# A change to a kernel

A Trainium2 kernel in Tile. Each change is traced through the code before it is run; then its result is given, and at the end why.

## The inputs

From the reference program:

~~~python
D_MODEL = 1024
BATCH = 1
SEQ = 1024
DEPTH = 1
D_MIX = D_MODEL
HEAD_DIM = 64
D_ATTN = D_MIX // 2
N_Q_HEADS = D_ATTN // HEAD_DIM
N_KV_HEADS = 2
Q_PER_KV = N_Q_HEADS // N_KV_HEADS
WINDOW = 128
BLOCK = WINDOW
D_SSM = D_MIX - D_ATTN
SSM_GROUP = 16
N_SSM_GROUPS = D_SSM // SSM_GROUP
STATE = 64
D_KV = N_KV_HEADS * HEAD_DIM
D_IN = D_ATTN + 2 * D_KV + D_SSM
D_FF = ((8 * D_MODEL // 3 + 127) // 128) * 128
N_MOD = 9
EPS = 1e-6
kernel_name = "hybrid_swa_sinks_s5_macaron_sandwich_adaln"
~~~

The reference program's inputs, by name, type and shape:

~~~text
x: float32 [1, 1024, 1024]
c: float32 [1, 1024]
w_ada: float32 [1, 1024, 9216]
b_ada: float32 [1, 9216]
g_pre_ff1: float32 [1, 1024]
g_post_ff1: float32 [1, 1024]
w1_gate: float32 [1, 1024, 2816]
w1_up: float32 [1, 1024, 2816]
w1_down: float32 [1, 2816, 1024]
g_pre_mix: float32 [1, 1024]
g_post_mix: float32 [1, 1024]
w_in: float32 [1, 1024, 1280]
attn_sinks: float32 [1, 8]
ssm_a_re: float32 [1, 32, 64]
ssm_a_im: float32 [1, 32, 64]
ssm_log_step: float32 [1, 32]
ssm_b_re: float32 [1, 32, 64, 16]
ssm_b_im: float32 [1, 32, 64, 16]
ssm_c_re: float32 [1, 32, 16, 64]
ssm_c_im: float32 [1, 32, 16, 64]
ssm_d: float32 [1, 512]
ssm_w_glu: float32 [1, 512, 512]
ssm_b_glu: float32 [1, 512]
g_attn_out: float32 [1, 512]
g_ssm_out: float32 [1, 512]
w_out: float32 [1, 1024, 1024]
g_pre_ff2: float32 [1, 1024]
g_post_ff2: float32 [1, 1024]
w2_gate: float32 [1, 1024, 2816]
w2_up: float32 [1, 1024, 2816]
w2_down: float32 [1, 2816, 1024]
~~~

## The kernel

This version passes the check below. Parts that the changes do not touch are left out, as marked.

~~~python
from contextlib import ExitStack
import numpy as np
import concourse.bass as bass
import concourse.tile as tile
from concourse import mybir
from concourse.masks import make_identity
from concourse._compat import with_exitstack
F32 = mybir.dt.float32
F32R = mybir.dt.float32r
I32 = mybir.dt.int32
AF = mybir.ActivationFunctionType
ALU = mybir.AluOpType
MUL, ADD, SUB, MAX, MIN = ALU.mult, ALU.add, ALU.subtract, ALU.max, ALU.min
P = 128
D = 1024
NK = 8
NT = 8
FF = 2816
NF = FF // P
EPS = 1e-6
NH = 8
BIG = 12582912.0
NEG = -1.0e30
@with_exitstack
def tile_layer(ctx: ExitStack, tc: tile.TileContext, a: dict, out: bass.AP, stage: str = "all"):
    nc = tc.nc
    pe, act, dve, pool, sp = nc.tensor, nc.scalar, nc.vector, nc.gpsimd, nc.sync
    cp = ctx.enter_context(tc.tile_pool(name="consts", bufs=1))
    sb = ctx.enter_context(tc.tile_pool(name="slots", bufs=1))
    sm = ctx.enter_context(tc.tile_pool(name="small", bufs=4))
    ps = ctx.enter_context(tc.tile_pool(name="banks", bufs=1, space=bass.MemoryType.PSUM))
    dr = ctx.enter_context(tc.tile_pool(name="dram", bufs=1, space=bass.MemoryType.DRAM))
    uid = [0]
    def slot(tag, shape, dt=F32):
        uid[0] += 1
        return sb.tile([P] + list(shape), dt, tag=tag, name=f"{tag}_{uid[0]}")
    def bank(tag, shape=(512,)):
        uid[0] += 1
        return ps.tile([P] + list(shape), F32, tag=tag, name=f"{tag}_{uid[0]}")
    def small(n, name):
        uid[0] += 1
# ... lines 42 to 49 stand in the diff
    def names(c, *idx):
        return tuple(f"{c}{i}" for i in idx)
    def split(hi, lo, src, eng=dve):
        act.copy(hi, src)
        eng.tensor_tensor(lo, src, hi.bitcast(F32), op=SUB)
    def mm3(psum, wh, wl, xh, xl, first, last, goes_on=False):
        pe.matmul(psum, wh, xh, start=first, stop=False, skip_group_check=goes_on)
        pe.matmul(psum, wh, xl, start=False, stop=False, skip_group_check=goes_on)
        pe.matmul(psum, wl, xh, start=False, stop=last, skip_group_check=goes_on)
    last_of = {}
    def pinned(f, *args, hold=True):
        traced = nc.cur_bb.bb.instructions
        n = len(traced)
        r = f(*args)
        for i in list(traced[n:]):
            prev = last_of.get(i.engine)
            if prev is not None:
                tc.add_manual_dep(
                    i, prev.name, mybir.DependencyInfo(mybir.DependencyClass.NoSync, mybir.DependencyReason.DATA),
                    reason="pinned",
                )
            if hold:
                last_of[i.engine] = i
        return r
    tr_rot = Rot("b6", "b7")
    o_rot = Rot(*names("h", *range(8)))
    ident = cp.tile([P, P], F32, name="ident")
    make_identity(nc, ident)
    ones = cp.tile([P, 2], F32, name="ones")
# ... lines 79 to 81 left out
    gsc = cp.tile([P, 3, 8], F32, name="gsc")
    ggc = cp.tile([P, 3, 8], F32, name="ggc")
    r8 = cp.tile([P, 16], F32, name="r8")
    rstd_a, rstd_s, ss_a = (cp.tile([P, 8], F32, name=x) for x in ("rstd_a", "rstd_s", "ss_a"))
    sink = cp.tile([P, NH], F32, name="sink")
    rows = cp.tile([8, 3, P], F32, name="rows")
    def load_c(eng):
        crow = slot("c0", [D])
        tc.keep_in_program_order(eng.dma_start(crow, a["c"].partition_broadcast(P)))
        act.activation(crow, crow, AF.Silu)
        return crow
    crow1 = slot("a24", [D])[0:1]
    tc.keep_in_program_order(sp.dma_start(crow1, a["c"].rearrange("(a d) -> a d", a=1)))
    ones_row = slot("h7", [P])[0:1]
    pool.memset(ones_row, 1.0)
    crow = slot("c0", [D])
    b_ada = cols[:, 0:72]
    gains = cols[:, 72:120].rearrange("p (v k) -> p v k", v=6)
    g_attn, g_ssm, b_glu, d_col = (cols[:, 120 + 4 * i : 124 + 4 * i] for i in range(4))
    x_d = [a["x"], dr.tile([NT, P, D], F32, name="x1_d"), dr.tile([NT, P, D], F32, name="x2_d"), out]
    row_d = dr.tile([3, D], F32, name="row_d")
    e_d = dr.tile([4, P, 4, 2, P], F32, name="e_d")
    f_d = dr.tile([4, P, 2, 4, P], F32, name="f_d")
# ... lines 105 to 113 stand in the diff
        dve.scalar_tensor_tensor(y, s, 1.5, y, op0=ADD, op1=MUL)
        return y
    def rstd_of(ss, n, count):
        v = small(n, "rsv")
        dve.tensor_scalar(v, ss, 1.0 / count, EPS, op0=MUL, op1=ADD)
        return rsqrt(v, n)
    def row_rstd(src, junk):
        ss = small(1, "ss")
        act.activation(junk, src, AF.Square, accum_out=ss)
        return rstd_of(ss, 1, D)
# ... lines 124 to 132 left out
    def mod(v):
        return modc[:, 8 * v : 8 * v + 8]
# ... lines 135 to 140 left out
    def gate_store(n):
        pt = bank(tr_rot(), [P])
# ... lines 143 to 147 left out
    def load_row(n, tag):
        r = slot(tag, [D])
        sp.dma_start(r, row_d[n].partition_broadcast(P))
        return r
    def turned(xs, b, scale=None):
        pt = bank(tr_rot(), [4, P])
# ... lines 154 to 161 left out
    def to_hf(t, xs, hf, *ns, scale=None):
        for b, n in enumerate(ns):
            pt = turned(xs, b, scale)
            for kk in range(4):
                k = 4 * b + kk
                dst = hf[k][:, t * P : (t + 1) * P]
# ... lines 168 to 181 left out
    def to_mix(t, xs, stage, b, i):
        pt = turned(xs, b)
        for kk in range(4):
            k = 4 * b + kk
            dst, src = by_j(stage[k], 16 * i, 16), pt[:, kk, :].rearrange("p (j l) -> p j l", j=8)
            scale, shift = gsc[:, 1, k : k + 1], mod(3)[:, k : k + 1]
# ... lines 188 to 192 left out
        pt = bank(f"b{4 + k % 4}", [4, P])
# ... lines 194 to 196 left out
        dst = stage.rearrange("p (j t l) -> p t j l", j=8, t=4)
        src = pt.rearrange("p t (j l) -> p t j l", j=8)
        scale, shift = gsc[:, 1, k : k + 1], mod(3)[:, k : k + 1]
# ... lines 200 to 207 left out
    def epilogue(n, t, f, grow, x_tag, j_tag, g_tag, normed, eng=dve):
# ... lines 209 to 211 left out
        eng.tensor_tensor(g, f, grow, op=MUL)
# ... lines 213 to 217 left out
    def epilogue_four(n, f, grow, junks, x_tags, junk_tag, normed):
        halves = slice(0, 512), slice(512, D)
        ss = small(8, "ss4")
        X = {}
# ... lines 222 to 234 left out
        def add(t):
            dve.scalar_tensor_tensor(X[t], f[t], X["r"][:, t : t + 1], X[t], op0=MUL, op1=ADD)
            sp.dma_start(x_d[n + 1][t], X[t])
            if normed:
                act.activation(slot(junk_tag, [D]), X[t], AF.Square, accum_out=X["ss"][:, t : t + 1])
        def second_norm():
            X["r"] = rstd_of(X["ss"], 4, D)
        def scaled(t):
            act.activation(f[t], X[t], AF.Identity, scale=X["r"][:, t : t + 1])
# ... lines 244 to 248 left out
    def epilogue_half(n, t, f, grow, x_tag, j_tag, normed):
        xt, junk = slot(x_tag, [D]), slot(j_tag, [D])
        sp.dma_start(xt, x_d[n][t])
        halves = slice(0, 512), slice(512, D)
        ss = small(2, "ssh")
        lo, hi = halves
# ... lines 255 to 273 left out
    class Weights:
        ORDER = ("1", "5", "6", "2", "7", "3", "4")
        FIRST = ("1", "2", "5", "6", "7", "3", "4")
        def __init__(self, w, first_tags, eng):
            self.w, self.first_tags, self.eng = w, first_tags, eng
            self.seq = [(u, m) for m in self.FIRST for u in (2, 3)]
            self.seq += [(u, m) for u in range(4, NF) for m in self.ORDER]
            self.raw, self.state, self.ops, self.n = {}, {}, {}, 0
            self.src, self.summed = {}, set()
            self.r_rot = Rot(*names("r", 0, 1, 2, 3))
            self.w_rot = Rot(*names("w", 0, 1, 2, 3))
            self.t_rot = Rot("t0", "t1")
        def load(self, u, c):
            if u >= NF or (u, c) in self.raw:
                return
            r = slot(self.r_rot(), [2, 512])
            sp.dma_start(r, self.w[u // 2, u % 2, c])
            self.raw[u, c] = r
            self.state.setdefault(u, {})
        def load_halves(self, u, c, tags):
            self.raw[u, c] = [slot(t, [512]) for t in tags]
            for f, r in enumerate(self.raw[u, c]):
                sp.dma_start(r, self.w[u // 2, u % 2, c][:, f])
            self.state.setdefault(u, {})
        def first(self, c):
# ... lines 299 to 308 stand in the diff
            self.summed.add(n)
            u, m = self.seq[n]
            for i in range(2):
                self.load(u, i)
            r0, r1, st = self.raw[u, 0], self.raw[u, 1], self.state[u]
            b11, b12, b21, b22 = r0[:, 0], r0[:, 1], r1[:, 0], r1[:, 1]
            if m == "5":
                dve.tensor_tensor(b11, b12, b11, op=SUB)
            if m == "6":
                st["t2"] = slot(self.t_rot(), [512])
                dve.tensor_tensor(st["t2"], b22, b11, op=SUB)
            if m == "7":
                dve.tensor_tensor(b12, b22, b12, op=SUB)
            if m == "4":
                dve.tensor_tensor(st["t2"], b21, st["t2"], op=SUB)
            self.src[n] = {"1": b11, "6": st.get("t2"), "2": b21, "5": b11, "7": b12, "3": b22, "4": st.get("t2")}[m]
        def conv(self, upto):
            while self.n < min(upto, len(self.seq)):
                u, m = self.seq[self.n]
                self.sum(self.n)
                op = slot(self.w_rot(), [2, 512], F32R)
                split(op[:, 0], op[:, 1], self.src.pop(self.n))
                self.ops[u, m] = op
                self.n += 1
                if m == "4":
                    for i in range(2):
                        self.load(u + 2, i)
# ... lines 336 to 342 stand in the diff
        def q(self, r, c, k):
            return self.hf[4 * c + k][:, 512 * r : 512 * r + 512]
        def put(self, name, k, src):
            o = slot(self.slots[name][k], [2, 512], F32R)
            split(o[:, 0], o[:, 1], src, self.eng if name == "a12" and k % 2 else dve)
            self.A.setdefault(name, []).append(o)
        def block(self, r, c, k):
            self.put(f"a{r + 1}{c + 1}", k, self.q(r, c, k))
        def summed(self, name, ks, f):
            q = {"s1": lambda k: self.q(1, 1, k), "s2": lambda k: self.q(1, 1, k), "s3": lambda k: self.q(1, 0, k),
                 "s4": lambda k: self.q(0, 1, k)}[name]
            ops = []
            for k in ks:
                f(k)
                o = slot(self.slots[name][k], [2, 512], F32R)
                act.copy(o[:, 0], q(k))
                self.A.setdefault(name, []).append(o)
                ops.append((o, q(k)))
# ... lines 361 to 365 left out
        def s1(self, *ks):
            q = self.q
            self.summed("s1", ks, lambda k: dve.tensor_tensor(q(1, 1, k), q(1, 0, k), q(1, 1, k), op=ADD))
        def s2(self, *ks):
            q = self.q
            self.summed("s2", ks, lambda k: dve.tensor_tensor(q(1, 1, k), q(1, 1, k), q(0, 0, k), op=SUB))
        def s3(self, *ks):
            q = self.q
            self.summed("s3", ks, lambda k: dve.tensor_tensor(q(1, 0, k), q(0, 0, k), q(1, 0, k), op=SUB))
        def s4(self, *ks):
            q = self.q
            self.summed("s4", ks, lambda k: dve.tensor_tensor(q(0, 1, k), q(0, 1, k), q(1, 1, k), op=SUB))
        def s12(self):
            q = self.q
            for k in range(4):
                dve.tensor_tensor(q(1, 1, k), q(1, 0, k), q(1, 1, k), op=ADD)
                self.put("s1", k, q(1, 1, k))
                dve.tensor_tensor(q(1, 0, k), q(0, 0, k), q(1, 0, k), op=SUB)
            for k in range(4):
                dve.tensor_tensor(q(1, 1, k), q(1, 1, k), q(0, 0, k), op=SUB)
                self.put("s2", k, q(1, 1, k))
                dve.tensor_tensor(q(0, 1, k), q(0, 1, k), q(1, 1, k), op=SUB)
        def s34(self):
            for k in range(4):
                self.put("s3", k, self.q(1, 0, k))
            for k in range(4):
                self.put("s4", k, self.q(0, 1, k))
        def first_part(self, r, c, k, us):
            x = self.A[f"a{r + 1}{c + 1}"][k]
# ... lines 395 to 401 stand in the diff
            for k in range(4):
                self.first_part(r, c, k, (0, 1))
                if between:
                    between(k)
        def first_done(self, r):
            for f in range(2):
                s = slot(o_rot(), [512])
                act.activation(s, self.pb[r, 0, f], AF.Silu)
                dve.tensor_tensor(s, s, self.pb[r, 1, f], op=MUL)
# ... lines 411 to 475 stand in the diff
    BANK_OF = {"1": 0, "6": 0, "7": 0, "4": 0, "2": 4, "5": 4, "3": 4}
    def down(n, wd, then, hook, last):
        g_d = g_ds[n // 2]
        ns = len(PRODUCTS) * NH_F
        L, R, raw, ops, late_ops, last_raw, last_ops = {}, {}, {}, {}, {}, {}, {}
        raw_rots = [Rot(*names("a", 20, 21, 22, 23)), Rot(*names("a", 11, 12, 13, 14, 15, 27)), Rot(*names("h", *range(6)))]
        a_rot, w_rot, piece_rot = Rot(*names("r", 0, 1, 2, 3)), Rot(*names("w", 0, 1, 2, 3)), Rot("t0", "t1")
        last_rot = Rot("a27", "w0", "w1", "r1")
        t1s, pb = {}, {}
        pieces = [(t, c, min(4, NH_F - c)) for t in range(4) for c in range(0, NH_F, 4)]
        state = {"load": 0, "sum": 0, "conv": 0, "lload": 0, "lconv": 0}
        def upto(key, n_, most, f):
            while state[key] < min(n_, most):
                f(state[key])
                state[key] += 1
        def load(s):
# ... lines 492 to 505 left out
        def sums(s):
            m, i = PRODUCTS[s // NH_F], s % NH_F
            k = s - NH_F - LAG
            if 0 <= k < NH_F:
                dve.tensor_tensor(R[k][:, 0], R[k][:, 1], R[k][:, 0], op=SUB)
            if m == "6":
                dve.tensor_tensor(L[i][:, 0], L[i][:, 0], R[i][:, 0], op=ADD)
            elif m == "5":
                t1s[i] = slot(piece_rot(), [512])
                dve.tensor_tensor(t1s[i], R[i][:, 1], L[i][:, 0], op=SUB)
            elif m == "3":
                dve.tensor_tensor(L[i][:, 1], L[i][:, 1], L[i][:, 0], op=SUB)
        def conv(s):
            m, i = PRODUCTS[s // NH_F], s % NH_F
            upto("load", s + 1, ns, load)
            upto("sum", s + 1, ns, sums)
            src = t1s.pop(i) if m == "5" else {"1": L, "2": L, "6": L, "3": R, "7": R}[m][i][:, m in "23"]
            g = raw.pop(s)
            x, w = slot(a_rot(), [2, 512], F32R), slot(w_rot(), [2, 512], F32R)
            split(x[:, 0], x[:, 1], g)
            split(w[:, 0], w[:, 1], src)
            ops[s] = (x, w)
            upto("load", s + 7 if s > 3 else s + 5, ns, load)
# ... lines 529 to 541 left out
        lo, hi = slice(0, 512), slice(512, D)
        on_first, on_both = epilogue_four(
            n, f, lambda: grow, Rot("h6", "h7"), names("a", 11, 12, 13, 14), "a15", then is not None)
        for s in range(ns):
# ... lines 546 to 551 left out
            pbs = pb[BANK_OF[m]]
            for t in range(4):
                tk = slice(t * P, (t + 1) * P)
# ... lines 555 to 567 left out
            if s == 2 * NH_F:
                grow = load_row(n, "c0")
# ... lines 570 to 611 left out
    mb = Rot(*names("b", *range(8)))
    class Stream:
        def __init__(self, items, r_rot, ahead):
            self.items, self.r_rot, self.ahead = items, r_rot, ahead
            self.raw, self.ready, self.i = {}, {}, 0
        def load(self, upto):
            while self.i < min(upto, len(self.items)):
                ap, shape = self.items[self.i][:2]
                r = slot(self.r_rot(), shape)
                sp.dma_start(r, ap)
                self.raw[self.i] = r
                self.i += 1
        def conv(self, i):
            if i >= len(self.items) or i in self.ready:
                return
            self.load(i + 1)
            ap, shape, th, tl, *gain = self.items[i]
            hi, lo = slot(th, shape, F32R), slot(tl, shape, F32R)
            r = self.raw.pop(i)
            if gain:
                act.activation(hi, r, AF.Identity, scale=gain[0])
                dve.scalar_tensor_tensor(lo, r, gain[0], hi.bitcast(F32), op0=MUL, op1=SUB)
            else:
                split(hi, lo, r)
            self.ready[i] = (hi, lo)
            self.load(i + 1 + self.ahead)
        def get(self, i):
            self.conv(i)
            return self.ready.pop(i)
    QKV = (0, 2, 1, 3, 4, 5)
    def mix_streams():
        sets = [("w2", "w3"), ("w0", "w1"), ("q4", "q3"), ("q0", "q1"), ("q2", "q5"), ("q6", "q7")]
# ... lines 644 to 650 stand in the diff
        return Stream(ins, Rot(*names("r", 2, 3, 0)), 2), Stream(us, Rot("w2", "w3"), 1), Stream(late, Rot("a18", "a19", "a20", "a21", "r0", "a9", "r0", "a9"), 1), Stream(shares, Rot(*names("w", 0, 1, 2, 3)), 3)
    def mix(hm, st, st_u, late, shares, todo, start):
        def hk(k, lo):
            return hm[lo][k]
        kT, vT = slot("a16", [D]), slot("a17", [D])
        qT = [slot(f"a{18 + m}", [D]) for m in range(4)]
        v_hi, v_lo = slot("a22", [NT, P], F32R), slot("a23", [NT, P], F32R)
        dsts = [kT, vT] + qT
        wq = {}
        def project(i, hf):
            pb = bank(mb(), [8, 64])
            project_in(i, hf, pb, range(NK))
            project_out(i, hf, pb)
        def project_in(i, hf, pb, ks):
            wh, wl = wq[i]
            for k in ks:
                xh, xl = (hk(k, lo).rearrange("p (j c) -> p j c", j=8)[:, :, 64 * hf : 64 * hf + 64] for lo in range(2))
                mm3(pb, wh[:, k, :], wl[:, k, :], xh, xl, k == 0, k == NK - 1)
        def project_out(i, hf, pb):
            blocks = dsts[i][:, 512 * hf : 512 * hf + 512].rearrange("p (t j l) -> p t j l", t=4, j=8)
            act.mul(blocks, pb.rearrange("p j (t l) -> p t j l", t=4), 0.125 if i >= 2 else 1.0)
            if i == 1:
                pt = bank(mb(), [4, P])
# ... lines 674 to 701 left out
        pinned(gate_columns, hold=False)
        project(1, 1)
        gate_store(1)
        bias = [slot(t, [4, 256]) for t in ("a24", "a25")]
# ... lines 706 to 708 left out
        A, E, SQ = {}, {}, {}
# ... lines 710 to 819 left out
        wo, mix_a = [], {}
# ... lines 821 to 908 left out
        def ss_out(q):
# ... lines 910 to 920 left out
            for gp in range(2):
                dst = yn.rearrange("p i (g b h) -> p b g i h", g=4, b=2)[:, gp]
                act.activation(dst, py[gp].rearrange("p g (i h) -> p g i h", i=8), AF.Gelu_apprx_tanh)
        def ss_turn(q):
            yn = Y.pop(q)
            y_t.append(slot(f"a{10 + q}", [D]))
            for ih in range(2):
                pt = bank(f"b{6 + ih}", [4, P])
                for i in range(4):
                    pe.transpose(pt[:, i, :], yn[:, 4 * ih + i, :], ident)
                dst = y_t[q].rearrange("p (t i l) -> p t i l", t=8, i=8)[:, :, 4 * ih : 4 * ih + 4, :]
# ... lines 932 to 936 left out
        acc = []
        def out_a(t):
            acc.append(slot(("r1", "c0", "r2", "r3", "a4", "a5", "a6", "a8")[t], [D]))
            hi, lo = (x[:, t % 2] for x in mix_a[t // 2])
            for dh in range(2):
                dk = slice(dh * 512, dh * 512 + 512)
# ... lines 943 to 946 left out
        def middle():
# ... lines 948 to 988 left out
            late.conv(4)
            shares.load(4)
            out_a(5)
            ss_turn(3)
            y_split(2)
            out_a(6)
# ... lines 995 to 1104 stand in the diff
        V = {}
        def T(name, shape=(16,)):
            if name not in V:
                V[name] = spr.tile([P] + list(shape), F32, name=name)
            return V[name]
        def exp_(dst, x):
            y, n, r, q, m = T("ex_y"), T("ex_n"), T("ex_r"), T("ex_q"), T("ex_m")
# ... lines 1112 to 1126 left out
        def step_base():
# ... lines 1128 to 1153 left out
            n, rd, t1, t2 = T("n"), T("rd"), T("t1"), T("t2")
            dve.tensor_scalar(n, zi, 0.15915494309189535, BIG, op0=MUL, op1=ADD)
            dve.tensor_scalar(n, n, BIG, None, op0=SUB)
            two_pi, src = 6.283185307179586, zi
            for bits in (5, 13, 21):
                c = np.round(two_pi * 2.0**bits) / 2.0**bits
                dve.scalar_tensor_tensor(rd, n, -float(c), src, op0=MUL, op1=ADD)
                two_pi, src = two_pi - c, rd
# ... lines 1162 to 1171 left out
            sn, cs = T("sn"), T("cs")
# ... lines 1173 to 1330 left out
    hf = [slot(f"q{k}", [D]) for k in range(NK)]
# ... lines 1332 to 1337 left out
    def load_in_order(tag, src, shape=(D,)):
# ... lines 1339 to 1346 left out
    def modulated(r, k, src, whole=True):
        x = g1.q(r, k // 4, k % 4)
        act.activation(x, src, AF.Identity, scale=gsc[:, 0, k : k + 1], bias=mod(0)[:, k : k + 1])
# ... lines 1350 to 1373 left out
        pt = bank(f"b{b}", [4, P])
# ... lines 1375 to 1382 left out
    def opening():
        for h in range(2):
            pc = bank(f"b{h}")
# ... lines 1386 to 1391 left out
        squares(0, 0, 1, eng=dve)
# ... lines 1393 to 1429 left out
        for k in range(4):
            g1.first_part(1, 0, k, (0,))
            if k % 2:
                for i in (k - 1, k):
                    pt = turn_in(1, 4 + i, diags, 6 + i % 2)
# ... lines 1435 to 1440 left out
        for k in range(4):
            g1.first_part(1, 0, k, (1,))
# ... lines 1443 to 1447 left out
        for k in range(4):
            g1.first_part(0, 1, k, (0, 1))
    xs = [load_in_order(f"a{t}", x_d[0][t]) for t in range(4)]
    sp.dma_start(cols, a["cols"])
    ada = [[load_in_order(ada_rot(), a["w_ada"][j]) for j in (8, 0)]]
    for u in range(2):
        w1.load(u, 0)
    ada += [[load_in_order(ada_rot(), a["w_ada"][j]) for j in (8 + k, k)] for k in range(1, 4)]
    xs += [load_in_order(f"a{t}", x_d[0][t]) for t in range(4, 8)]
    ss = [small(4, "s4") for _ in range(2)]
# ... lines 1458 to 1474 stand in the diff
                w1.load(u, i)
        g1.s1(0, 1, 2, 3)
        w1.conv(3)
        g1.first_done(0)
        g1.s2(0, 1, 2, 3)
        g1.first(1, 1)
        g1.first_done(1)
    pinned(second_half_1)
    ada_rest = [j for v in (2, 4, 3, 7, 6) for j in range(8 * v, 8 * v + 8)]
    rest_rot = Rot(*names("q", *range(6)))
    prep, stored, ada_raw = [], [], []
    def ada_step(i):
        while ada_rest and len(ada_raw) < 5:
            j = ada_rest.pop(0)
            ada_raw.append((j, ada_load(j, rest_rot())))
        if i % 14 in (1, 2, 3, 4, 5, 6, 7, 8, 9, 11):
            ada_block(*ada_raw.pop(0))
# ... lines 1492 to 1511 left out
    ins, us, late, shares = mix_streams()
    hm = [[], []]
    stages = {}
    def to_mix_(f, t):
# ... lines 1516 to 1522 left out
        def steps(t, b):
            if not stage and len(ts) > 1:
                stage.extend(slot(f"h{k}", [P * len(ts)]) for k in range(NK))
            elif not stage:
                for i in range(2):
                    x = slot(f"t{i}" if t == 6 else f"h{i}", [4, P])
                    stage.extend(x[:, k] for k in range(4))
# ... lines 1530 to 1534 left out
    def before_mix():
        ins.load(3)
        ins.conv(0)
    def dump(n):
        for t in range(NT):
            xt = slot("q0", [D])
            sp.dma_start(xt, x_d[n][t])
            sp.dma_start(out[t], xt)
    todo = down(0, a["w1_d"], to_mix_, hook2, before_mix)
    if stage == "ffn1":
        return dump(1)
# ... lines 1546 to 1575 stand in the diff
def layout(i):
    g = {k: np.asarray(v) for k, v in i.items()}
    c = np.ascontiguousarray
    o = {}
    o["x"] = c(g["x"][0].reshape(NT, 16, 8, D).transpose(0, 2, 1, 3).reshape(NT, P, D))
    o["c"] = c(g["c"][0])
# ... lines 1582 to 1596 left out
    wo = g["w_out"][0]
# ... lines 1598 to 1612 left out
    bias = np.where((dist >= 0) & (dist < P), -slope[:, None, None] * dist, NEG)
# ... lines 1614 to 1631 left out
~~~

## The check

Each version is built for the chip and then run in the instruction-level simulator with its race detector on. The run must end, and the outputs must be finite and agree with the reference within bounds. A version can fail by a data race, a semaphore race, a deadlock, NaN or inf, wrong values, a read of memory that it has not written, or a refusal by the build. The simulator fills memory that was never written with NaN and refuses most reads of bytes that still belong to an earlier tile. Tile gives a tile its slot at its first write; tiles of one tag take their slots in the order in which the code first writes them, while other ready work may be reordered; a deadlock over slots is found when the kernel is built.

## Change 1, to the kernel above

~~~diff
--- before.py
+++ after.py
@@ -42,8 +42,10 @@
         return sm.tile([P, n], F32, tag=f"s_{name}_{n}", name=f"s{uid[0]}")
     class Rot:
         def __init__(self, *tags):
-            self.tags, self.i = tags, 0
+            self.tags, self.i, self.ahead = tags, 0, []
         def __call__(self):
+            if self.ahead:
+                return self.ahead.pop(0)
             t = self.tags[self.i % len(self.tags)]
             self.i += 1
             return t
@@ -105,9 +107,11 @@
     tw_d = dr.tile([4, P, 2, 512], F32, name="tw_d")
     kp_d = dr.tile([512, 240], F32, name="kp_d")
     g_ds = [dr.tile([NF // 2, 7, P, 512], F32, name=f"g_d{i}") for i in range(2)]
-    def rsqrt(v, n):
+    def rsqrt(v, n, beside=None):
         s, y = small(n, "rss"), small(n, "rsy")
         act.activation(s, v, AF.Sqrt)
+        if beside:
+            beside()
         dve.reciprocal(y, s)
         dve.scalar_tensor_tensor(s, y, -0.5, y, op0=MUL, op1=MUL)
         dve.tensor_tensor(s, s, v, op=MUL)
@@ -299,10 +303,12 @@
             for u in range(2):
                 self.load(u, c)
                 for f in range(2):
-                    op = slot(self.w_rot() if c == 0 else self.first_tags[2 * u + f], [2, 512], F32R)
-                    r = self.raw[u, c]
-                    split(op[:, 0], op[:, 1], r[f] if isinstance(r, list) else r[:, f], self.eng if c == 0 else dve)
-                    self.ops[u, f, c] = op
+                    self.first_op(u, f, c)
+        def first_op(self, u, f, c):
+            op = slot(self.w_rot() if c == 0 else self.first_tags[2 * u + f], [2, 512], F32R)
+            r = self.raw[u, c]
+            split(op[:, 0], op[:, 1], r[f] if isinstance(r, list) else r[:, f], self.eng if c == 0 else dve)
+            self.ops[u, f, c] = op
         def sum(self, n):
             if n >= len(self.seq) or n in self.summed:
                 return
@@ -336,7 +342,8 @@
                 self.sum(self.n)
     A_OF = {"1": "a11", "2": "a12", "3": "s4", "4": "a22", "5": "s1", "6": "s2", "7": "s3"}
     class GateUp:
-        def __init__(self, n, wt, hf, slots, eng):
+        def __init__(self, n, wt, hf, slots, eng, bank_of=(0, 4)):
+            self.bank_of, self.U = bank_of, {}
             self.g_d, self.wt, self.hf, self.slots, self.eng = g_ds[n // 2], wt, hf, slots, eng
             self.pb_rot = Rot(*names("b", 0, 1, 2, 3, 4, 5))
             self.A, self.pb, self.st = {}, {}, {}
@@ -395,7 +402,7 @@
             for u in us:
                 for f in range(2):
                     if c == 0 and k == 0:
-                        self.pb[r, u, f] = bank(f"b{4 * r + 2 * u + f}")
+                        self.pb[r, u, f] = bank(f"b{self.bank_of[r] + 2 * u + f}")
                     w = self.wt.ops[u, f, c][:, :, k * P : (k + 1) * P]
                     mm3(self.pb[r, u, f], w[:, 0], w[:, 1], x[:, 0], x[:, 1], c == 0 and k == 0, c == 1 and k == 3)
         def first(self, r, c, between=None):
@@ -411,65 +418,65 @@
                 self.result(0, r, f, s)
             if r == 1:
                 with tc.high_priority():
-                    self.sums(0, [self.st[1, 0]] + [slot(o_rot(), [512]) for _ in range(3)])
+                    self.sums(0, [self.st[0, 1, 0]] + [slot(o_rot(), [512]) for _ in range(3)])
         def result(self, pair, r, f, s):
-            self.st[r, f] = s
+            self.st[pair, r, f] = s
             if (r, f) != (1, 0):
                 sp.dma_start(self.g_d[pair, {(0, 0): 0, (0, 1): 1, (1, 1): 3}[r, f]], s)
         def sums(self, pair, dst):
-            a11, a12, a21, a22 = (self.st[i] for i in ((0, 0), (0, 1), (1, 0), (1, 1)))
+            a11, a12, a21, a22 = (self.st.pop((pair, *i)) for i in ((0, 0), (0, 1), (1, 0), (1, 1)))
             s1, s2, s3, s4 = dst
             for m, d, x, y, op in ((7, s3, a11, a21, SUB), (5, s1, a21, a22, ADD), (6, s2, s1, a11, SUB), (3, s4, a12, s2, SUB)):
                 dve.tensor_tensor(d, x, y, op=op)
                 sp.dma_start(self.g_d[pair, m - 1], d)
-        def rest(self, hook, pin):
-            U = {}
-            wt = self.wt
-            CHAIN = {"1": 0, "6": 0, "7": 0, "4": 0, "5": 1, "3": 1, "2": 2}
-            def step(u, m):
-                op, x = wt.ops.pop((u, m)), self.A[A_OF[m]]
-                st = U.setdefault(u, {})
-                opens = m in "152"
-                if opens:
-                    st["b", CHAIN[m]] = bank(self.pb_rot())
-                pb = st["b", CHAIN[m]]
-                for k in range(4):
-                    wk = op[:, :, k * P : (k + 1) * P]
-                    mm3(pb, wk[:, 0], wk[:, 1], x[k][:, 0], x[k][:, 1], opens and k == 0, k == 3, m in "6743")
-                def done(r, f, src, dst):
-                    if u % 2 == 0:
-                        act.activation(dst, src, AF.Silu)
-                        st[r, f] = dst
-                    else:
-                        s = U[u - 1][r, f]
-                        dve.tensor_tensor(s, s, src, op=MUL)
-                        self.result(u // 2, r, f, s)
-                def new(key):
-                    st[key] = slot(o_rot(), [512])
-                    return st[key]
-                def add(dst):
-                    dve.tensor_tensor(dst, dst, pb, op=ADD)
-                    return dst
-                if m == "1":
-                    act.copy(new("c11"), pb)
-                elif m == "5":
-                    act.copy(new("c22"), pb)
-                elif m == "6":
-                    act.copy(new("c12"), pb)
-                elif m == "2":
-                    done(0, 0, add(st["c11"]), st["c11"])
-                elif m == "7":
-                    done(1, 1, add(st["c22"]), st["c22"])
-                elif m == "3":
-                    done(0, 1, add(st["c12"]), st["c12"])
-                elif m == "4":
-                    done(1, 0, pb, new("c21") if u % 2 == 0 else None)
-                    if u % 2:
-                        self.sums(u // 2, [st["c11"], st["c22"], st["c12"], slot(o_rot(), [512])])
-            for i, (u, m) in enumerate(wt.seq):
-                pin(wt.conv, i + 3)
-                pin(step, u, m)
-                hook(i)
+        CHAIN = {"1": 0, "6": 0, "7": 0, "4": 0, "5": 1, "3": 1, "2": 2}
+        def step(self, u, m):
+            U, wt, CHAIN = self.U, self.wt, self.CHAIN
+            op, x = wt.ops.pop((u, m)), self.A[A_OF[m]]
+            st = U.setdefault(u, {})
+            opens = m in "152"
+            if opens:
+                st["b", CHAIN[m]] = bank(self.pb_rot())
+            pb = st["b", CHAIN[m]]
+            for k in range(4):
+                wk = op[:, :, k * P : (k + 1) * P]
+                mm3(pb, wk[:, 0], wk[:, 1], x[k][:, 0], x[k][:, 1], opens and k == 0, k == 3, m in "6743")
+            def done(r, f, src, dst):
+                if u % 2 == 0:
+                    act.activation(dst, src, AF.Silu)
+                    st[r, f] = dst
+                else:
+                    s = U[u - 1][r, f]
+                    dve.tensor_tensor(s, s, src, op=MUL)
+                    self.result(u // 2, r, f, s)
+            def new(key):
+                st[key] = slot(o_rot(), [512])
+                return st[key]
+            def add(dst):
+                dve.tensor_tensor(dst, dst, pb, op=ADD)
+                return dst
+            if m == "1":
+                act.copy(new("c11"), pb)
+            elif m == "5":
+                act.copy(new("c22"), pb)
+            elif m == "6":
+                act.copy(new("c12"), pb)
+            elif m == "2":
+                done(0, 0, add(st["c11"]), st["c11"])
+            elif m == "7":
+                done(1, 1, add(st["c22"]), st["c22"])
+            elif m == "3":
+                done(0, 1, add(st["c12"]), st["c12"])
+            elif m == "4":
+                done(1, 0, pb, new("c21") if u % 2 == 0 else None)
+                if u % 2:
+                    self.sums(u // 2, [st["c11"], st["c22"], st["c12"], slot(o_rot(), [512])])
+        def rest(self, hook, pin, begin=0):
+            for i, (u, m) in enumerate(self.wt.seq):
+                if i >= begin:
+                    pin(self.wt.conv, i + 3)
+                    pin(self.step, u, m)
+                    hook(i)
     NH_F = NF // 2
     PRODUCTS = ("1", "2", "6", "5", "3", "7")
     LAG = 4
@@ -644,7 +651,7 @@
         ins = [(a["w_qkv"][i], [NK, P], *sets[j]) for j, i in enumerate(QKV)]
         us = [(a["w_u"][i], [2, 512], f"q{2 * i}", f"q{2 * i + 1}") for i in range(4)]
         outs = [("a24", "a25"), ("a26", "a27"), ("w0", "w1"), ("w2", "w3")]
-        outs2 = outs[:2] + [("a0", "a1"), ("a2", "a3")]
+        outs2 = [("a0", "a1"), ("a2", "a3")] + outs[:2]
         late = [(a["w_out"][i], [D], *outs[i], g_attn[:, i : i + 1]) for i in range(4)]
         late += [(a["w_glu"][i], [4, P], f"h{4 + 2 * (i % 2)}", f"h{5 + 2 * (i % 2)}") for i in range(4)]
         shares = [(a["w_out"][4 + i], [D], *outs2[i], g_ssm[:, i : i + 1]) for i in range(4)]
@@ -995,110 +1002,251 @@
             y_split(3)
             late.conv(5)
             out_a(7)
+            shares.conv(0)
+            shares.conv(1)
         pinned(middle)
+        halves = slice(0, 512), slice(512, D)
         mix_s = [[slot(f"a{16 + 2 * m + i}", [D], F32R) for i in range(2)] for m in range(4)]
         sqs = slot("a7", [D])
-        y_rot, s_rot = Rot("t0", "t1", "h0", "h1"), Rot("h2", "h3")
-        for m in range(4):
-            gh, gl = late.get(4 + m)
-            for hf in range(2):
-                tk = slice(hf * 512, hf * 512 + 512)
-                pb = bank(mb())
+        y_rot, s_rot, j_rot = Rot("t0", "t1", "h0", "h1"), Rot("h2", "h3"), Rot("t0", "t1", "h6", "h7")
+        hf, Y2 = [], {}
+        g2 = start(hf)
+        wt = g2.wt
+        def glu_out(j):
+            m, tk, y2 = j // 2, halves[j % 2], Y2.pop(j)
+            split(mix_s[m][0][:, tk], mix_s[m][1][:, tk], y2)
+            if m == 0:
+                act.activation(sqs[:, tk], y2, AF.Square)
+            else:
+                s2 = slot(s_rot(), [512])
+                act.activation(s2, y2, AF.Square)
+                dve.tensor_tensor(sqs[:, tk], sqs[:, tk], s2, op=ADD)
+        def glu():
+            for j in range(8):
+                m, tk = j // 2, halves[j % 2]
+                if j % 2 == 0:
+                    gh, gl = late.get(4 + m)
+                pb = bank(("b0", "b1", "b6", "b7")[j % 4])
                 for k in range(4):
                     mm3(pb, gh[:, k, :], gl[:, k, :], y_hl[k][0][:, tk], y_hl[k][1][:, tk], k == 0, k == 3)
-                y2 = slot(y_rot(), [512])
+                Y2[j] = y2 = slot(y_rot(), [512])
                 act.activation(y2, pb, AF.Sigmoid, bias=b_glu[:, m : m + 1])
                 dve.tensor_tensor(y2, y2, y_t[m][:, tk], op=MUL)
-                split(mix_s[m][0][:, tk], mix_s[m][1][:, tk], y2)
-                if m == 0:
-                    act.activation(sqs[:, tk], y2, AF.Square)
-                else:
-                    s2 = slot(s_rot(), [512])
-                    act.activation(s2, y2, AF.Square)
-                    dve.tensor_tensor(sqs[:, tk], sqs[:, tk], s2, op=ADD)
-            if m < 2:
-                late.conv(6 + m)
-            shares.conv(m)
-        wo = [shares.get(i) for i in range(4)]
-        grow = load_row(1, "a12")
-        hf = [slot(f"q{k}", [D]) for k in range(NK)]
-        g2 = start(hf)
-        wt = g2.wt
-        halves = slice(0, 512), slice(512, D)
-        j_rot = Rot(*names("h", 4, 5, 6, 7))
-        X, S = {}, {}
-        def share(t):
+                if j:
+                    glu_out(j - 1)
+                if j in (1, 3):
+                    shares.conv(2 + j // 2)
+                if j in (2, 4):
+                    late.conv(5 + j // 2)
+                if j == 4:
+                    wt.load(0, 0)
+        X, N, R, grow = {}, {}, {}, []
+        X_TAGS = "q4", "q5", "q6", "q7", "a10", "a11", "a13", "a27"
+        def x_load(t):
+            X[t] = slot(X_TAGS[t], [D])
+            sp.dma_start(X[t], x_d[1][t])
+        def share(t, dh, ms):
+            if ms[0] == 0:
+                X["p", t, dh] = bank(f"b{(2 * t + dh + 2) % 6}")
             tk = slice(t * P, (t + 1) * P)
-            pbs = [bank(f"b{(2 * t + dh) % 6}") for dh in range(2)]
-            for dk, pb in zip(halves, pbs):
-                for m in range(4):
-                    mm3(pb, mix_s[m][0][:, tk], mix_s[m][1][:, tk], wo[m][0][:, dk], wo[m][1][:, dk], m == 0, m == 3)
-            if t == 0:
-                pc = bank(tr_rot(), [8])
-                for i in range(NT):
-                    pe.matmul(pc[:, i : i + 1], sqs[:, i * P : (i + 1) * P], ones[:, 0:1], start=True, stop=True)
-                dve.tensor_copy(rstd_s, rstd_of(pc, 8, 512))
-            X[t] = slot(("a10", "a11", "a13")[t % 3], [D])
-            sp.dma_start(X[t], x_d[1][t])
+            for m in ms:
+                mm3(X["p", t, dh], mix_s[m][0][:, tk], mix_s[m][1][:, tk], wo[m][0][:, halves[dh]], wo[m][1][:, halves[dh]], m == 0, m == 3)
+        def share_all(t):
+            for dh in range(2):
+                share(t, dh, range(4))
+        def joined(t):
+            p = t // 2
             if t % 2 == 0:
-                S[t // 2] = small(4, "s4"), small(2, "ssn2")
-            ss = S[t // 2][0]
-            for dh, (dk, pb) in enumerate(zip(halves, pbs)):
-                f = acc[t][:, dk]
-                dve.scalar_tensor_tensor(f, pb, rstd_s[:, t : t + 1], f, op0=MUL, op1=ADD)
+                if p not in N:
+                    N[p] = small(4, "s4")
+                X["ss", p] = small(4, "s4")
+            for dh in range(2):
+                f = acc[t][:, halves[dh]]
+                dve.scalar_tensor_tensor(f, X.pop(("p", t, dh)), rstd_s[:, t : t + 1], f, op0=MUL, op1=ADD)
                 i = 2 * dh + t % 2
-                act.activation(slot(j_rot(), [512]), f, AF.Square, accum_out=ss[:, i : i + 1])
-            dve.tensor_tensor(acc[t], acc[t], grow, op=MUL)
-        def joined(p):
-            ss, sn = S[p]
-            dve.tensor_tensor(ss[:, 0:2], ss[:, 0:2], ss[:, 2:4], op=ADD)
-            r = rstd_of(ss[:, 0:2], 2, D)
+                act.activation(slot(j_rot(), [512]), f, AF.Square, accum_out=X["ss", p][:, i : i + 1])
+        def gated(t):
+            dve.tensor_tensor(acc[t], acc[t], grow[0], op=MUL)
+        def norm(p, shares_, residual, beside):
+            lo, hi = 0 if shares_ else 2, 4 if residual else 2
+            if shares_:
+                ss = X.pop(("ss", p))
+                dve.tensor_tensor(N[p][:, 0:2], ss[:, 0:2], ss[:, 2:4], op=ADD)
+            v = small(hi - lo, "rsv")
+            dve.tensor_scalar(v, N[p][:, lo:hi], 1.0 / D, EPS, op0=MUL, op1=ADD)
+            r = rsqrt(v, hi - lo, beside)
+            if shares_:
+                R[p] = r[:, 0:2]
+            if residual:
+                R["x", p - 1] = r[:, 2 - lo : hi - lo]
+        def added(p):
+            if p + 1 not in N:
+                N[p + 1] = small(4, "s4")
             for i in range(2):
                 t = 2 * p + i
-                dve.scalar_tensor_tensor(X[t], acc[t], r[:, i : i + 1], X[t], op0=MUL, op1=ADD)
+                dve.scalar_tensor_tensor(X[t], acc[t], R[p][:, i : i + 1], X[t], op0=MUL, op1=ADD)
                 sp.dma_start(x_d[2][t], X[t])
-                act.activation(acc[t], X[t], AF.Square, accum_out=sn[:, i : i + 1])
-            r = rstd_of(sn, 2, D)
+                act.activation(acc[t], X[t], AF.Square, accum_out=N[p + 1][:, 2 + i : 3 + i])
+        def scaled(p, second=dve):
             for i in range(2):
-                t = 2 * p + i
-                act.activation(acc[t], X[t], AF.Identity, scale=r[:, i : i + 1])
+                t, r = 2 * p + i, R["x", p][:, i : i + 1]
+                if i and second is dve:
+                    dve.tensor_scalar(acc[t], X[t], r, None, op0=MUL)
+                else:
+                    act.activation(acc[t], X[t], AF.Identity, scale=r)
         def turn(c, k):
-            pt = bank(tr_rot(), [4, P])
+            pt = bank(("b6", "b7")[k % 2], [4, P])
             for i in range(4):
                 pe.transpose(pt[:, i, :], acc[4 * c + i][:, k * P : (k + 1) * P], ident)
-            act.activation(
-                g2.q(c, k // 4, k % 4), pt.rearrange("p t q -> p (t q)"), AF.Identity,
-                scale=gsc[:, 2, k : k + 1], bias=mod(6)[:, k : k + 1],
-            )
-        for t in range(4):
-            share(t)
-            if t == 2:
-                joined(0)
-        share(4)
-        joined(1)
-        share(5)
-        for k in range(4):
-            turn(0, k)
-            g2.block(0, 0, k)
-        wt.load(0, 0)
-        wt.load_halves(1, 0, ("h0", "h1"))
-        share(6)
-        joined(2)
-        wt.first(0)
-        share(7)
-        joined(3)
+            X["t", c, k] = pt.rearrange("p t q -> p (t q)")
+        def turned_in(c, k):
+            dst, src = g2.q(c, k // 4, k % 4), X.pop(("t", c, k))
+            scale, shift = gsc[:, 2, k : k + 1], mod(6)[:, k : k + 1]
+            if k % 2:
+                dve.tensor_scalar(dst, src, scale, shift, op0=MUL, op1=ADD)
+            else:
+                act.activation(dst, src, AF.Identity, scale=scale, bias=shift)
+        def both_shares():
+            grow.append(load_row(1, "a12"))
+            for t in range(4):
+                x_load(t)
+            share(0, 0, range(4))
+            glu_out(7)
+            wt.load_halves(1, 0, ("h0", "h1"))
+            share(0, 1, range(2))
+            pc = bank("b6", [8])
+            for i in range(NT):
+                pe.matmul(pc[:, i : i + 1], sqs[:, i * P : (i + 1) * P], ones[:, 0:1], start=True, stop=True)
+            share(0, 1, range(2, 4))
+            dve.tensor_copy(rstd_s, rstd_of(pc, 8, 512))
+            wt.load_halves(0, 1, ("h2", "h3"))
+            wt.load_halves(1, 1, ("h4", "h5"))
+            for t in range(4, 7):
+                x_load(t)
+            share_all(1)
+            joined(0)
+            wt.first_op(0, 0, 0)
+            gated(0)
+            wt.first_op(0, 1, 0)
+            share_all(2)
+            joined(1)
+            wt.first_op(1, 0, 0)
+            gated(1)
+            norm(0, True, False, lambda: wt.first_op(1, 1, 0))
+            share_all(3)
+            joined(2)
+            added(0)
+            gated(2)
+            share_all(4)
+            joined(3)
+            norm(1, True, True, lambda: gated(3))
+            scaled(0, act)
+            share_all(5)
+            joined(4)
+            added(1)
+            share_all(6)
+            norm(2, False, True, lambda: gated(4))
+            scaled(1)
+            joined(5)
+            hf.extend(slot(f"q{k}", [D]) for k in range(NK))
+            turn(0, 0)
+            turn(0, 1)
+            share(7, 0, range(4))
+            norm(2, True, False, lambda: gated(5))
+            turned_in(0, 0)
+            turned_in(0, 1)
+            g2.block(0, 0, 0)
+            joined(6)
+            g2.block(0, 0, 1)
+            gated(6)
+            turn(0, 2)
+            turn(0, 3)
+            share(7, 1, range(4))
+            x_load(7)
+            turned_in(0, 2)
+            turned_in(0, 3)
+            g2.block(0, 0, 2)
+            g2.first_part(0, 0, 0, (0, 1))
+            turn(0, 4)
+            joined(7)
+            g2.block(0, 0, 3)
+            added(2)
+            g2.first_part(0, 0, 1, (0, 1))
+            turn(0, 5)
+            gated(7)
+            turned_in(0, 4)
+            turned_in(0, 5)
+            g2.block(0, 1, 0)
+            g2.first_part(0, 0, 2, (0, 1))
+            turn(0, 6)
+            norm(3, True, True, lambda: g2.block(0, 1, 1))
+            wt.first_op(0, 0, 1)
+            scaled(2)
+            wt.first_op(0, 1, 1)
+            turned_in(0, 6)
+            g2.first_part(0, 0, 3, (0, 1))
+            turn(0, 7)
+            wt.first_op(1, 0, 1)
+            turned_in(0, 7)
+            wt.first_op(1, 1, 1)
+            for u, i in ((2, 0), (3, 0), (2, 1), (3, 1)):
+                wt.load(u, i)
+            g2.first_part(0, 1, 0, (0, 1))
+            added(3)
+            g2.block(0, 1, 2)
+            g2.first_part(0, 1, 1, (0, 1))
+            norm(4, False, True, lambda: g2.block(0, 1, 3))
+            scaled(3)
+            g2.first_part(0, 1, 2, (0, 1))
+            turn(1, 0)
+            turn(1, 1)
+            o_rot.ahead, o_rot.i = [*names("h", *range(8)), "t1", *names("h", 0, 1, 4, 5, 6, 7)], 0
+            wt.w_rot.ahead = list(names("a", 0, 1, 2, 3))
+            g2.pb_rot.ahead = list(names("b", 4, 5, 6, 7, 6, 7))
+            wt.conv(1)
+            g2.first_part(0, 1, 3, (0, 1))
+            turned_in(1, 0)
+            turned_in(1, 1)
+            turn(1, 2)
+            turn(1, 3)
+            wt.conv(2)
+            turned_in(1, 2)
+            turned_in(1, 3)
+            g2.first_done(0)
+            g2.step(2, "1")
+            turn(1, 4)
+            turn(1, 5)
+            g2.block(1, 0, 0)
+            g2.block(1, 0, 1)
+            wt.conv(3)
+            turned_in(1, 4)
+            turned_in(1, 5)
+            g2.step(3, "1")
+            turn(1, 6)
+            turn(1, 7)
+            g2.block(1, 0, 2)
+            wt.conv(4)
+            g2.block(1, 0, 3)
+            turned_in(1, 6)
+            turned_in(1, 7)
+            g2.step(2, "2")
+            g2.block(1, 1, 0)
+            g2.block(1, 1, 1)
+            g2.step(3, "2")
+            g2.block(1, 1, 2)
+            g2.block(1, 1, 3)
+            g2.first(1, 0)
+            g2.s1(0, 1, 2, 3)
+            g2.s2(0, 1, 2, 3)
+            wt.conv(7)
+            g2.first(1, 1)
+            g2.s3(0, 1, 2, 3)
+            g2.first_done(1)
+        pinned(glu)
+        wo = [shares.get(i) for i in range(4)]
         if stage == "mix":
             return None
-        g2.first(0, 0, lambda k: [turn(0, 4 + 2 * k + i) for i in range(2)] if k < 2 else None)
-        for k in range(4):
-            g2.block(0, 1, k)
-        wt.first(1)
-        g2.first(0, 1, lambda k: [turn(1, 2 * k + i) for i in range(2)])
-        for k in range(4):
-            g2.block(1, 0, k)
-        g2.first(1, 0)
-        for k in range(4):
-            g2.block(1, 1, k)
+        pinned(both_shares)
         return g2
     def prep_phases():
         spr = ctx.enter_context(tc.tile_pool(name="ssm", bufs=1))
@@ -1458,17 +1606,6 @@
     ada += [[load_in_order(ada_rot(), a["w_ada"][j]) for j in (8 + k, k)] for k in range(4, 7)]
     pinned(opening)
     sp.dma_start(sink, a["sinks"].partition_broadcast(P))
-    def second_half(g):
-        for i in range(2):
-            g.wt.load(2, i)
-        for i in range(2):
-            g.wt.load(3, i)
-        g.first_done(0)
-        g.wt.conv(3)
-        g.s12()
-        g.first(1, 1)
-        g.first_done(1)
-        g.s34()
     def second_half_1():
         for u in (2, 3):
             for i in range(2):
@@ -1546,30 +1683,31 @@
     def start(hf):
         return GateUp(2, Weights(a["w2_gu"], names("a", 16, 17, 18, 19), dve), hf, {
             "a11": names("a", 7, 9, 14, 15), "a12": names("a", 20, 21, 22, 23), "a21": names("a", 24, 25, 26, 27),
-            "s4": names("a", 24, 25, 26, 27), "a22": names("a", 10, 11, 12, 13), "s1": names("a", 8, 4, 5, 6),
-            "s2": names("a", 0, 1, 2, 3), "s3": names("a", 16, 17, 18, 19)}, dve)
+            "s3": names("a", 24, 25, 26, 27), "a22": names("a", 10, 11, 12, 13), "s1": names("a", 8, 4, 5, 6),
+            "s2": names("a", 0, 1, 2, 3), "s4": names("a", 16, 17, 18, 19)}, dve, (0, 0))
     g2 = mix(hm, ins, us, late, shares, todo, start)
     if stage in ("u", "ypre"):
         return
     if stage == "mix":
         return dump(2)
-    second_half(g2)
     last_c, last_ada, last_raw = [], list(range(64, 72)), []
     def hook3(i):
-        if i < 5:
+        if 5 <= i < 9:
+            pinned(g2.s4, i - 5)
+        if i < 10:
             return
         if not last_c:
             last_c.append(load_c(pool))
         while last_ada and len(last_raw) < 3:
             j = last_ada.pop(0)
             last_raw.append((j, ada_load(j, rest_rot())))
-        if last_raw and i > 8 and i % 2:
+        if last_raw and i > 13 and i % 2:
             ada_block(*last_raw.pop(0), last_c[0])
         if i == 40:
             gate_row(2, 8, True)
         if i == 44:
             gate_store(2)
-    g2.rest(lambda i: pinned(hook3, i), pinned)
+    g2.rest(lambda i: pinned(hook3, i), pinned, 4)
     down(2, a["w2_d"], None, lambda i: None, lambda: None)
 def _cols(v, n):
     return np.asarray(v, dtype=np.float32).reshape(n, P).T
~~~

### Trace

1. Hunks in order.
- `Rot`: an `ahead` list, popped before the rotation.
- `rsqrt`: an optional `beside()` between the Sqrt and the reciprocal.
- `Weights.first` split into `first_op(u, f, c)`; tags `w_rot` or `first_tags`.
- `GateUp`: `bank_of`, `U`; the `first_part` bank becomes `bank_of[r] + 2u + f`.
- `st` keyed by pair; `step` lifted out of `rest`, which gains `begin`.
- `outs2` reordered: shares 0, 1 go to a0..a3, shares 2, 3 to a24..a27.
- `mix` tail rewritten as `glu` and `both_shares`, both pinned; new X tags, norms, turns and `ahead` lists.
- `second_half` removed.
- `start`: the s3 and s4 tags swapped, `bank_of=(0, 0)`; `hook3` runs `s4`; `rest` begins at 4.

2. Does `stage == "mix"` matter? It now returns before `both_shares`, so `x_d[2]` is unwritten on that path. The default is `"all"`, which runs both functions.

3. Small tiles. `sm` has `bufs=4` and a tag per name and width. In `both_shares` the `s_s4_4` tiles are N0..N4 and ss0..ss3.
- First writes in code order: ss0 (joined 0), N0 (norm 0), ss1 (joined 2), N1 (added 0), ss2 (joined 4), N2 (added 1), ss3 (joined 6), N3 (added 2), N4 (added 3).
- ss0 and N0 die in norm(0); ss1 and N1 in norm(1); ss2 in the second norm(2).
- N2 is last read in `norm(2, True, False)`; N3 and ss3 in norm(3).
- At most two or three are live against four slots, so no wait forms.

4. Is every N column written before it is read?
- norm(0): `lo, hi = 0, 2`, written by its own add.
- norm(1, T, T): 0:4, with columns 2, 3 from `added(0)`.
- norm(2, F, T): 2:4 from `added(1)`. `r[:, 2-lo : hi-lo]` = `r[:, 0:2]`, stored as R["x", 1], which `scaled(1)` reads.
- norm(3, T, T): 2:4 from `added(2)`.
- norm(4, F, T): `N[4]` comes from `added(3)`.
- `rsy_2` results: R0 dies at added(0), Rx1 at scaled(1), R2 at added(2), Rx3 at scaled(3). All fit in four slots.

5. Value order per token. The squares in `joined` read `f` before `gated` overwrites it; Tile orders that write after the read. `added(p)` needs both tokens gated:
- gated(0), gated(1) precede added(0).
- gated(2) and gated(3) (beside norm 1) precede added(1).
- gated(4), gated(5) precede added(2).
- gated(7) precedes added(3).
The turns of c=0 follow scaled(0) and scaled(1). `turn(1, 0)` follows scaled(3). The arithmetic matches the removed `joined`.

6. Share banks, `(2t+dh+2) % 6`: t0 b2, b3; t1 b4, b5; t2 b0, b1; t3 b2, b3; t6 b2, b3; t7 b4, b5.
- `share_all(t+3)` always follows `joined(t)`: joined(0) precedes share 3, joined(3) precedes share 6, joined(4) precedes share 7.
- `first_part(0,0,0)` takes b0..b3, after joined(5) (b0, b1) and joined(6) (b2, b3).
- `pc` sits in b6, a different bank from the open group in b3, so its `start=True` clears no bits of that group.
- `share(0, 0, range(4))` precedes `glu_out(7)`. It reads tokens 0:128 of `mix_s[3]`, the half written by `glu_out(6)` at j=7, so those bytes exist. `pc` follows `glu_out(7)`.

7. Turns on b6/b7. Each `turn(c, k+2)` follows `turned_in(c, k)`; turn(0,6) follows turned_in(0,4), and turn(0,7) follows turned_in(0,5). The hf tiles q4..q7 reuse the tags of X0..X3, last read in scaled(1); `turned_in(0, 4)` comes later.

8. Step banks. `pb_rot.ahead` is b4, b5, b6, b7, b6, b7, and `FIRST` gives seq (2,1), (3,1), (2,2), (3,2), (2,5), (3,5), (2,6)...
- (2,1) takes b4 and (3,1) takes b5; chain 0 stays open until "4".
- (2,2) takes b6 and (3,2) takes b7, after turned_in(1,6) and (1,7), and both are drained in the step.
- `first(1, 0)` retakes b0..b3 after `first_done(0)` read them.
- In `rest`, (2,5) takes b6 and (3,5) takes b7. The next opening is (4,1) on b0, after `first_done(1)`.

9. `w_rot`. The first_op calls with c=0 hold w0..w3 and are read again by `first(1, 0)`.
- conv 1..4 take a0..a3 from `ahead`. Those held wo[0], wo[1], last read by share(7,1).
- s2 writes a0..a3 after the four steps have consumed those operands.
- `conv(7)` takes w0..w2 after `first(1, 0)`. At i=4 `conv(7)` does nothing, and i=5 takes w3.

10. `o_rot`. The `ahead` list has 15 entries.
- first_done(0): h0, h1. (2,1): h2. (3,1): h3.
- first_done(1): h4, h5, then sums h6, h7 and t1.
- (2,5): h0; (3,5): h1; (2,6): h4; (3,6): h5; (2,4) c21: h6; the last sums take h7.
- The raw halves in h0..h5 were consumed by first_op before those reuses. h0 and h1 are free after the pair-0 sums.
- t1 conflict? `t_rot` gives t0 at sum (2,6), reached by `conv(7)`, and t1 at (3,6), at i=5 or slightly earlier. Lines before 342 are partly left out. The sums tile in t1 is released by its store to `g_d`, which depends on no later step.
- The rotation then restarts at h0 for u=4, after pair 1 ends.

11. `st` keys. step (3,2) stores `(1,0,0)` before first_done(1) pops the pair-0 keys; the pair key keeps them apart.

12. Operand tags.
- a11 (a7, 9, 14, 15): sqs in a7 died at `pc`. y_t in a10..a13 died in glu, before X4, grow, X5, X6.
- a12 (a20..23) and the first_tags (a16..19) reuse `mix_s`, last read in share(7,1), which comes earlier.
- X7 in a27 follows wo[3] (a26, a27), and `x_load(7)` is placed after share(7,1).
- a21 takes a24..27 after scaled(3). a22 takes a10..13 after gated(7) and scaled(3).
- s1 (a8, 4, 5, 6) takes acc tags after the turns.
- s3 takes a24..27 after `first(1, 0)`; s4 takes a16..19 after `first(1, 1)`.
- s4 is built at i=5..8; its first use, (2,"3"), is i=10. s4 = q01 − s2 is formed in place after s2.

13. Raw loads on r0..r3.
- `wt.load(0, 0)` takes r0 at j=4. Which late item sits in r0 depends on lines partly shown. The late rotation gives item 6 r0, converted at j=2, and item 7 a9, converted at j=4.
- (2,0), (3,0), (2,1), (3,1) take r1, r2, r3, r0. acc0, acc2, acc3 hold r1..r3 and were last read by turn(0,7), just before those loads. r0 was released by first_op(0,1,0).

14. Work inside `glu`.
- `late.conv(6)` writes h4, h5 after item 4's use at j=0, 1; `late.conv(7)` writes h6, h7 after j=3.
- `y_rot` has four slots and at most two tiles are live.
- shares 2, 3 take a24..27, which held late 0, 1, read by `out_a` in `middle`.
- shares 0, 1 take a0..a3 inside `middle` after `out_a(7)`. The earlier tenants of a0..a3 and the tags of `y_hl` are in lines left out.

15. Weighing. No printed line gives an unwritten read, a bank clash or a slot cycle, and Tile generates the semaphores. The riskiest new access is the a27 slot for X7, closed by placing `x_load(7)` after `share(7, 1, range(4))`. A pinned slot deadlock through unseen tags remains possible. The forecast is a pass.

Verdict before the run: it passes the check (chance of passing: 72 in 100).

### Result

The version deadlocked.

~~~text
DeadlockException: Deadlock detected!
Tile q4_1644_9734 (needed by I-9735, InstDMACopy from kernel.py::130) is waiting for a slot of tag 'q4' of pool 'slots' (bufs=1); all of that tag's slots are held by q4_1520_8967.
Tile a20_1961_12271 (needed by I-12272, InstDMACopy from kernel.py::501) is waiting for a slot of tag 'a20' of pool 'slots' (bufs=1); all of that tag's slots are held by a20_1550_9108.
Tile a21_1965_12281 (needed by I-12282, InstDMACopy from kernel.py::501) is waiting for a slot of tag 'a21' of pool 'slots' (bufs=1); all of that tag's slots are held by a21_1555_9134.
Tile t1_1624_9579 (needed by I-9586, InstTensorTensor from kernel.py::430) is waiting for a slot of tag 't1' of pool 'slots' (bufs=1); all of that tag's slots are held by t1_1615_9504.
Tile h1_1629_9620 (needed by I-9621, InstTensorCopy from kernel.py::461) is waiting for a slot of tag 'h1' of pool 'slots' (bufs=1); all of that tag's slots are held by h1_1578_9288.
If the tiles on a line above must be live at the same time, raise bufs= for their tag or give some of them another tag.
  line 1766, in kernel: with tile.TileContext(nc, schedule_with_timeline_sim=True) as tc:
~~~

## Trying a fix

Step 10 left the t1 overlap open; it is the fault. `wt.conv(7)` converts seq 0 to 6, then its closing `self.sum(self.n)` sums item 7, (3, "6"), whose `st["t2"]` takes t1: t1_1615. Four slots of `s3`, then h4, h5, h6, h7 lead to t1_1624, the last tile of `first_done(1)`'s `sums`. t1_1615 is needed until `conv` of (3, "4"), pinned behind those sums, so neither can proceed. The message's h1_1629 is c22 of (3, "5"), waiting for h1_1578, still to be read by the sums. q4_1644 is `hook3`'s load, waiting for `hf[4]` and `s4`; a20_1961 and a21_1965 are `down`'s loads behind the steps. The change set it off with `"t1"` in `o_rot.ahead` beside `wt.conv(7)`. Item 7 must be summed after the sums tile: `conv(6)` does that without another tag, and `rest` at i=4 calls `conv(7)` itself.

~~~diff
--- before.py
+++ after.py
@@ -1239,5 +1239,5 @@
             g2.s1(0, 1, 2, 3)
             g2.s2(0, 1, 2, 3)
-            wt.conv(7)
+            wt.conv(6)
             g2.first(1, 1)
             g2.s3(0, 1, 2, 3)
~~~

`conv(6)` ends with sum(6), which takes only t0. The sums tile then gets t1 and frees it by its store, before (3, "6") asks for it. Items 4 and 5 are still converted before `rest` begins at i=4, item 6 by its `conv(7)` on w2 after `first(1, 0)`. The h tags follow once the sums run. The other four waits in the message hang on this one. Left-out lines in `mix` and `down` could still hide a second fault. Chance of passing: 86 in 100.

The patched version deadlocked.

~~~text
DeadlockException: Deadlock detected!
Tile q4_1644_9734 (needed by I-9735, InstDMACopy from kernel.py::130) is waiting for a slot of tag 'q4' of pool 'slots' (bufs=1); all of that tag's slots are held by q4_1520_8967.
Tile a20_1961_12271 (needed by I-12272, InstDMACopy from kernel.py::501) is waiting for a slot of tag 'a20' of pool 'slots' (bufs=1); all of that tag's slots are held by a20_1550_9108.
Tile a21_1965_12281 (needed by I-12282, InstDMACopy from kernel.py::501) is waiting for a slot of tag 'a21' of pool 'slots' (bufs=1); all of that tag's slots are held by a21_1555_9134.
If the tiles on a line above must be live at the same time, raise bufs= for their tag or give some of them another tag.
  line 1766, in kernel: with tile.TileContext(nc, schedule_with_timeline_sim=True) as tc:
~~~

### A second try, on top of the first

The first fault is gone: the t1 and h1 lines vanished; another one it hid remains. Counted from t1_1624, q4_1644 is `hook3`'s first `ada_load` at i=10; it waits for `hf[4]`, q4_1520, whose last reader is `s4` for k=0 at i=5. No tile before it waits for a slot, so order edges must hold `s4` back. `pinned(g2.s4, i - 5)`, a line of the change, runs inside `pinned(hook3, i)`. The inner call chains `s4`'s instructions and sets `last_of`; the outer loop meets the same instructions again and makes the first DVE one wait for `last_of`, likely the later DVE subtraction in left-out lines, which waits for the first. The lone `act.copy` waits for itself. The a20 and a21 lines are `down`'s loads behind the blocked steps. One pin suffices: the hook's. No other printed pin nests.

~~~diff
--- before.py
+++ after.py
@@ -1694,5 +1694,5 @@
     def hook3(i):
         if 5 <= i < 9:
-            pinned(g2.s4, i - 5)
+            g2.s4(i - 5)
         if i < 10:
             return
~~~

The outer call still pins each `s4` instruction once, in code order at i=5 to 8, so no edge points forward and `hf[4]` is released before q4_1644 needs it. The s4 operands exist before (2, "3") at i=10, on a16..a19 freed by `first(1, 1)`. No tile or bank is added. Unprinted code in `ada_block`, `gate_row` or `down` may hide a third fault, and values are yet to be compared, but the printed order supports a pass. Chance of passing: 87 in 100.

The patched version passed the check.

The check passes with both edits (the patched version was not run on a chip). `conv(6)` alone cleared only the t1 and h1 waits; the second edit was not run alone. In the first try, "converts seq 0 to 6" should read 4 to 6, and "The other four waits in the message hang on this one" held for h1 only. The patch cures both order cycles, but delays entry 6's conversion and entry 7's sum to `rest`. A tag that nothing holds at that point, in place of `"t1"` in `o_rot.ahead`, should mend the first too; that was not run. In the second try, "The lone `act.copy`" rests on left-out lines of `summed`; whatever they hold, the outer call's edge goes to the same instruction or to a later one on its engine, so the cycle stands.

## Why change 1 failed

With `bufs=1`, tiles of a tag take the slot in write order, so a holder whose last read is pinned behind the borrower's first write closes a cycle. Before the change `o_rot` gave `sums` only h tags.

The second rule comes from `pinned`: it walks all that its call traced, against `last_of`. Nested, it meets instructions that the inner call already recorded, and adds an edge from the first on an engine to itself or to a later one. Before the change `second_half(g2)` made the s4 operands in `s12` and `s34`, outside `pinned`.

On a chip. The build stops while the instructions are being ordered, so no program exists and nothing reaches a chip.

The trace in hindsight. Step 10 asked the right question and closed it on a wrong order: "t1 at (3,6), at i=5 or slightly earlier. Lines before 342 are partly left out." It assumed that (3, "6") is summed after `g2.first_done(1)`, and checked only that the sums tile would be released, not who held t1 when it was first written.

The deciding line was printed: `self.sum(self.n)` stands as context just above `A_OF`, at the indentation of the `while` body of `conv`.

Step 15's "No printed line gives ... a slot cycle" is therefore false, and the possible deadlock it placed in unseen tags lay in printed ones. Steps 1 and 12 also passed over `pinned(g2.s4, i - 5)` standing inside `pinned(hook3, i)`, the second line that the patched version changes.

To carry over. When a change lends a one-slot tag of one rotation to another through an override list, run every prefetching call before it to its last statement, look-ahead included, and find the tag's holder and that holder's last read. If that read must come after the borrower's first write, through a pin or any other chain of edges, the build deadlocks. Check too that a wrapper which chains instructions to the last one recorded does not walk again over instructions that an inner call of it has already recorded.
